# A change to a kernel

A Trainium2 kernel in raw Bass. Each change is traced through the code before it is run; then its result is given, and at the end why.

## The inputs

From the reference program:

~~~python
D_MODEL = 1024
BATCH = 1
SEQ = 256
DEPTH = 2
MIX_WIDTH = D_MODEL
HEAD_DIM = 64
ATTN_WIDTH = D_MODEL // 2
N_Q_HEADS = ATTN_WIDTH // HEAD_DIM
N_KV_HEADS = N_Q_HEADS // 4
KV_WIDTH = N_KV_HEADS * HEAD_DIM
WINDOW = 128
BLOCK = 128
ROPE_THETA = 500000.0
ROPE_DIM = HEAD_DIM // 4
CONV_WIDTH = D_MODEL // 4
CONV_K = 3
POOL_WIDTH = D_MODEL // 4
POOL_WINDOWS = (2, 4, 8, 16)
POOL_GROUP = POOL_WIDTH // len(POOL_WINDOWS)
IN_WIDTH = ATTN_WIDTH + 2 * KV_WIDTH + 3 * CONV_WIDTH + POOL_WIDTH
IN_SPLITS = (ATTN_WIDTH,
             ATTN_WIDTH + KV_WIDTH,
             ATTN_WIDTH + 2 * KV_WIDTH,
             ATTN_WIDTH + 2 * KV_WIDTH + CONV_WIDTH,
             ATTN_WIDTH + 2 * KV_WIDTH + 2 * CONV_WIDTH,
             ATTN_WIDTH + 2 * KV_WIDTH + 3 * CONV_WIDTH)
PEER_HEADS = 8
PEER_NKEYS = 128
PEER_EXPERTS = PEER_NKEYS * PEER_NKEYS
PEER_QDIM = 256
PEER_TOPK = 16
PEER_CHUNK = 128
EPS = 1e-6
MASK_VALUE = -1e30
RMS_EPS = 1e-6
Q_BLOCK = 128
def setup_inputs(seed=0):
    out = dict(first_inputs(seed))
    for name, value in second_inputs(seed + 1).items():
        if name != "x":
            out[name + "_2"] = value
    return out
def setup_inputs(seed=0):
    import zlib
    import numpy as np
    out = dict(_drawn_inputs(seed))
    spreads = {}
    factors = {'norm1_g': 3.192,
     'norm2_g': 20.043,
     'q_norm_g': 8.0,
     'k_norm_g': 8.0,
     'attn_sink': 8.0,
     'mla_q_norm_2': 5.907,
     'mla_kv_norm_2': 2.963,
     'pool_scale': 2.942,
     'rel_bias_2': 3.349,
     'norm_mix_post_2': 6.021,
     'norm_mlp_pre_2': 5.667,
     'norm_mlp_post_2': 6.268,
     'diff_lambda_2': 6.849,
     'diff_subln_2': 8.0}
    for name, (base, spread) in spreads.items():
        noise = np.random.default_rng([zlib.crc32(name.encode()), seed]).standard_normal(out[name].shape)
        drawn = base * np.exp(spread * noise) if base else spread * noise
        out[name] = __import__('jax').numpy.asarray(drawn.astype(out[name].dtype))
    for name, factor in factors.items():
        out[name] = (out[name] * factor).astype(out[name].dtype)
    return out
~~~

## The kernel

This version passes the check below. Parts that the changes do not touch are left out, as marked.

~~~python
from contextlib import ExitStack
import numpy as np
import concourse.bass as bass
from concourse import mybir
F32 = mybir.dt.float32
F32R = mybir.dt.float32r
I32 = mybir.dt.int32
U32 = mybir.dt.uint32
ALU = mybir.AluOpType
ACT = mybir.ActivationFunctionType
X = mybir.AxisListType.X
P = 128
D = 1024
S = 256
T = S // P
KD = D // P
# ... lines 17 to 22 left out
PH, PK = 8, 16
NKEYS = 128
PLACES = 2
HALVES = ((0, 0), (0, 1), (1, 0))
# ... lines 27 to 32 stand in the diff
LQ = NOPE + ROPE2
QR, KVR = 256, 128
# ... lines 35 to 44 left out
ROUND_MAGIC = 1.5 * 2 ** 23
# ... lines 46 to 48 left out
class Ring:
    def __init__(self, full, free, uses, per_full=1):
        self.full, self.free, self.per_full = full, free, per_full
        self.at, self.per, self.base, self.nth = {}, {}, {}, {}
# ... lines 53 to 62 left out
    def buf(self, block, name):
        return self.at[block, name]
# ... lines 65 to 68 left out
    def free_at(self, block, l, name):
        return self.free[self.buf(block, name)], self.count(block, l, name)
    def full_at(self, block, l, name, more=0):
        return self.full[self.buf(block, name)], (self.count(block, l, name) + more) * self.per_full
    def emptied_at(self, block, l, name):
        return self.free[self.buf(block, name)], self.count(block, l, name) + 1
    def full_sem(self, block, name):
        return self.full[self.buf(block, name)]
    def free_sem(self, block, name):
        return self.free[self.buf(block, name)]
class Signal:
    def __init__(self, sem, a=0, b=0, step=1, primed=0):
        self.sem, self.step, self.primed = sem, step, primed
        self.per = {"a": a, "b": b}
        self.base = {"a": 0, "b": DEPTH * a}
    def at(self, block, l, k):
        return self.sem, (self.base[block] + l * self.per[block] + k) * self.step + self.primed
    def two_before(self, block, l, k):
        return self.sem, self.base[block] + l * self.per[block] + k
class Region:
    def __init__(self, tensor, start=0):
        self.t, self.at = tensor, start
    def take(self, *shape):
        n = int(np.prod(shape))
        v = self.t[:, self.at:self.at + n]
        self.at += n
        if len(shape) == 2:
            v = v.rearrange("p (a b) -> p a b", a=shape[0])
        elif len(shape) == 3:
            v = v.rearrange("p (a b c) -> p a b c", a=shape[0], b=shape[1])
        elif len(shape) == 4:
            v = v.rearrange("p (a b c d) -> p a b c d", a=shape[0], b=shape[1], c=shape[2])
        return v
def spread(ap, axis, n):
    v = ap.unsqueeze(axis)
    shape = list(v.shape)
    shape[axis] = n
    return v.broadcast_to(shape)
SLABS_A = [f"in{i}" for i in range(4)] + ["out0", "out1"] + [f"wq{i}" for i in range(4)]
SLABS = {
# ... lines 109 to 137 left out
PACK_AT = {}
# ... lines 139 to 158 left out
def two_blocks(nc, io, out):
    ctx = ExitStack()
    with ctx:
        def sem(name):
            return ctx.enter_context(nc.semaphore(name))
        def sb(name, shape, dt=F32):
            return ctx.enter_context(nc.sbuf_tensor(name, shape, dt))
        acc = ctx.enter_context(nc.psum_tensor("acc", [P, 2, 4, S], F32))
        prob_ps = ctx.enter_context(nc.psum_tensor("prob_ps", [P, 2, 512], F32))
        turn_ps = ctx.enter_context(nc.psum_tensor("turn_ps", [P, 2, 512], F32))
        gate_ps = acc[:].rearrange("p b n s -> p b (n s)")
        y_ps = acc[:].rearrange("p b (n x) s -> p b n (x s)", n=2)
        slabs = Ring([sem("slab_full0"), sem("slab_full1")], [None, None], SLABS, per_full=32)
        accs = Ring([sem("acc_full0"), sem("acc_full1")], [sem("acc_free0"), sem("acc_free1")], ACCS)
        turns = Ring([sem("turn_full0"), sem("turn_full1")], [sem("turn_free0"), sem("turn_free1")], TURNS)
        probs = Ring([sem("prob_full0"), sem("prob_full1")], [sem("prob_free0"), sem("prob_free1")], PROBS)
        consts_in = sem("consts_in")
# ... lines 176 to 179 left out
        piece_in = [sem(f"piece_in{p}") for p in range(4)]
        bias_row_in = sem("bias_row_in")
        ada_used, ada_sum = sem("ada_used"), sem("ada_sum")
        ada_out, ada_kept = sem("ada_out"), sem("ada_kept")
        htr_hi = Signal(sem("htr_hi"), a=1)
# ... lines 185 to 192 left out
        post_gains = Signal(sem("post_gains"), b=3, step=16)
        up_weights = Signal(sem("up_weights"), b=4, step=16)
# ... lines 195 to 198 left out
        pre_gain = Signal(sem("pre_gain"), b=1, step=16)
# ... lines 200 to 206 left out
        sink_exp = Signal(sem("sink_exp"), a=4, b=0)
        conv_ready = Signal(sem("conv_ready"), a=1, b=0)
# ... lines 209 to 216 stand in the diff
        act_rows = Signal(sem("act_rows"), a=S // TOKG)
        gates_full = Signal(sem("gates_full"), a=S // TOKG, primed=2)
# ... lines 219 to 225 left out
        u_in = [Signal(sem(f"u_in{q}"), a=NKEYS // PLACES, step=16) for q in range(PLACES)]
        v_in = [Signal(sem(f"v_in{q}"), a=NKEYS // PLACES, step=16) for q in range(PLACES)]
# ... lines 228 to 242 left out
        t5_out = sem("t5_out")
        t5_skew = sem("t5_skew")
# ... lines 245 to 249 left out
        passed = {e: sem(f"passed_{e}") for e in ("sp", "pe", "dve", "pool")}
        x = sb("x", [P, T, D])
        ident = sb("ident", [P, P])
        iota = sb("iota", [P, P])
        small = sb("small", [P, 1024])
        with ExitStack() as first:
            arena, slab, hT = (first.enter_context(nc.sbuf_tensor(n, shape, F32)) for n, shape in
                               (("arena", [P, ARENA]), ("slab", [P, 2, 4096]), ("hT", [P, KD, S])))
        with ExitStack() as second:
            def half(name, shape, dt=F32R):
                return second.enter_context(nc.sbuf_tensor(name, shape, dt))
            half("beside_gates", [P, NKEYS * S + D + 2 * S], F32)
            hTr = half("hTr", [P, 2, KD, S])
# ... lines 263 to 267 left out
        expert_v = slab[:, 0, 2 * D:4 * D].rearrange("p (q d) -> p q d", q=PLACES)
        sr = Region(small)
# ... lines 270 to 275 stand in the diff
        rden = sr.take(2, 4)
        mx = sr.take(4)
        nm = sr.take(2, 4)
        esink = sr.take(2, 4)
        sinks = sr.take(8)
        dsum = sr.take(16)
# ... lines 282 to 290 left out
        ang, turnsN, redu, absr = sr.take(48), sr.take(48), sr.take(48), sr.take(48)
        turn_keys = sr.take(3, STEP * TOKG)
        second_keys = sr.take(STEP * TOKG)
# ... lines 294 to 299 stand in the diff
        hn = ra.take(T, D)
        z = ra.take(T, D)
# ... lines 302 to 330 left out
        rb = Region(arena, 8192 + 2048)
        scores = rb.take(T, 16, NKEYS)
        pqT = rb.take(2, 4, S)
# ... lines 334 to 346 stand in the diff
        gate2 = rc.take(D)
        ga = rc.take(2, S)
        cbc = rc.take(KD, P)
        keys0, keysT = rc.take(2, P), rc.take(2, P)
        ada_acc = rc.take(2, 512)
        bias_row = rc.take(512)
# ... lines 353 to 365 left out
        bias = rd.take(8, T, S)
# ... lines 367 to 392 left out
        with ExitStack() as third:
            def place(name, *shape, dt=F32R):
                return third.enter_context(nc.sbuf_tensor(name, [P, *shape], dt))
# ... lines 396 to 415 left out
        skewed = r5.take(8, T, S)
# ... lines 417 to 422 left out
        t5_dram = nc.dram_tensor("t5_rows", [8, 512], F32).ap()
# ... lines 424 to 468 left out
            sp.sem_inc(passed["sp"], 1)
# ... lines 470 to 472 left out
        def packed(block, l, name, n=4096, k=None, width=512):
            src = io[f"pack_{block}"][l][:, PACK_AT[block][name]:PACK_AT[block][name] + n]
# ... lines 475 to 478 left out
            src = src.rearrange("p (k n) -> p k n", k=k)
            return [(dst[:, a:a + k // 2], src[:, a:a + k // 2]) for a in (0, k // 2)]
        def ada_piece_in(sp, pieces, row, l, i, p, s):
# ... lines 482 to 484 left out
                    sp.sem_inc(passed["sp"], 1)
# ... lines 486 to 489 left out
            first = i * 4096 + 1024 * p
            cols = slice(first, first + 1024) if isinstance(i, int) else bass.ds(first, 1024)
            sp.dma_start(pieces[:, p], io["pack_a"][l][:, cols].rearrange("p (k n) -> p k n", k=2))\
                .then_inc(piece_in[p], 16)
        def slabs_a(sp, l):
            if l == 0:
                sp.dma_start(cT, io["c_turned"]).then_inc(c_in, 16)
            for i, name in enumerate(SLABS["a"][l]):
# ... lines 498 to 503 left out
                if l == 0:
                    if name == "ada3":
                        sp.dma_start(x[:], io["x"][0].rearrange("(t p) d -> p t d", p=P)).then_inc(x_in, 16)
                        at = PACK_AT["a"]["ada0"]
                        for h in range(2):
# ... lines 509 to 515 stand in the diff
            v = io["peer_v"][l].rearrange("(n p) d -> n p d", p=P)
            sp.wait_ge(*accs.full_at("a", l, "wq2"))
            sp.sem_inc(passed["sp"], 1)
# ... lines 519 to 521 left out
            def next_u(i, q):
                sp.wait_ge(*ut_dve.at("a", l, i - 1))
                sp.sem_inc(passed["sp"], 1)
                sp.dma_start(expert_u[:, q], u[i]).then_inc(u_in[q].sem, 16)
            def next_v(i, q):
                sp.wait_ge(*v_lo.at("a", l, i - 1))
                sp.sem_inc(passed["sp"], 1)
# ... lines 529 to 546 left out
                        sp.sem_inc(passed["sp"], 1)
# ... lines 548 to 562 left out
        def mlp_raw(name, where=slab):
            ks = KD if name.startswith("up") else 4
            v = where[:, slabs.buf("b", name), :]
            return lambda h: v[:, 2048 * h:2048 * h + 2048].rearrange("p (k n) -> p k n", k=ks)
        def mlp_source(name, l):
            src = io["pack_b"][l][:, PACK_AT["b"][name]:PACK_AT["b"][name] + 4096]
# ... lines 569 to 594 left out
                    sp.sem_inc(passed["sp"], 1)
# ... lines 596 to 629 left out
                sp.sem_inc(passed["sp"], 1)
# ... lines 631 to 636 left out
        def _(pe):
# ... lines 638 to 643 left out
            def w8(block, name):
                v = slab_at(name, block).rearrange("p (k n) -> p k n", k=KD)
                return lambda k, a=0, n=512: v[:, k, a:a + n]
# ... lines 647 to 654 left out
            def columns_T(dst, w, lhs, a):
                for k in range(KD):
                    ins = pe.matmul(dst, w(k, a, P), lhs[:, k, :], start=(k == 0), stop=(k == KD - 1))
                return ins
            def gemm_T(block, l, use):
                w = w8(block, use)
                pe.wait_ge(*slabs.full_at(block, l, use))
                pe.wait_ge(*accs.free_at(block, l, use))
                for j in range(4):
                    ins = columns_T(acc[:, accs.buf(block, use), j, :], w, hT, j * P)
                ins.then_inc(accs.full_sem(block, use), 1)
# ... lines 666 to 754 left out
            for l in range(DEPTH):
                def ada_added(s, dst):
                    pe.wait_ge(ada_sum, s + 1)
                    pe.matmul(dst, ones, ada_acc[:, s % 2], start=True, stop=True).then_inc(ada_out, 1)
# ... lines 759 to 852 left out
                pe.wait_ge(*accs.emptied_at("a", l, "pool1"))
                gemm_nat("a", l, "out0", lhs=mixT)
                if l == 0:
                    pe.wait_ge(ada_kept, 4)
                    ada_added(5, prob_ps[:, 0])
                    ada_added(6, prob_ps[:, 1])
# ... lines 859 to 883 stand in the diff
                    pe.wait_ge(t5_skew, 16 * 16)
                    pe.wait_ge(t5_kept, 1)
                    for h in range(8):
                        if h >= 2:
                            pe.wait_ge(t5_done, h - 1)
                        pe.matmul(prob_ps[:, h % 2, :], flip, skewed[:, h].rearrange("p t s -> p (t s)"),
# ... lines 890 to 897 stand in the diff
                pe.wait_ge(*accs.emptied_at("a", l, "s2"))
                pe.wait_ge(*accs.emptied_at("a", l, "s3"))
# ... lines 900 to 911 left out
                pe.wait_ge(*accs.emptied_at("a", l, "s3"))
# ... lines 913 to 923 left out
                def combine(i, m, first=False, last=False):
                    pe.wait_ge(*wt_ready.at("a", l, i + 1))
                    pe.wait_ge(*v_lo.at("a", l, i + 1))
                    for t in range(T):
                        for k, (wh, vh) in enumerate(HALVES):
                            for n in range(2):
                                ins = pe.matmul(y_ps[:, t, n, :], wtr[:, m % 2, wh, t * P:t * P + P],
                                                vr[:, vh, n * 512:n * 512 + 512],
                                                start=first and k == 0, stop=last and k == 2)
                    if last:
                        ins.then_inc(y_full.sem, 1)
# ... lines 935 to 940 stand in the diff
                activations(2, 2)
                combine(1, 1)
                def four(first):
# ... lines 944 to 968 left out
            for l in range(DEPTH):
# ... lines 970 to 1096 left out
                for j in range(8):
                    pe.wait_ge(*u_ready.at("b", l, j + 1))
                    for n in range(GC):
# ... lines 1100 to 1108 left out
                        if j == 7:
                            ins.then_inc(accs.full_sem("b", f"dn{n}"), 1)
# ... lines 1111 to 1115 left out
        def keep_turned(eng, block, l, use, dst, rows=P, n=512):
            eng.wait_ge(*turns.full_at(block, l, use))
            src = turn_ps[0:rows, turns.buf(block, use), 0:n]
            if len(dst.shape) == 3:
                src = src.rearrange("p (k s) -> p k s", k=dst.shape[1])
            copy(eng, dst, src).then_inc(turns.free_sem(block, use), 1)
        def copy(eng, dst, src):
            return eng.copy(dst, src) if eng is nc.scalar else eng.tensor_copy(dst, src)
        def keep_probs(eng, block, l, g, i):
            use = f"pt{g}_{i}"
# ... lines 1126 to 1162 stand in the diff
            def load(sem, dst, src):
                act.dma_start(dst, src).then_inc(sem, 16)
            def wide(row, n):
                return row.unsqueeze(0).broadcast_to([P, n])
            def keep_acc(block, l, use, *pairs):
                act.wait_ge(*accs.full_at(block, l, use))
                for dst, src in pairs[:-1]:
                    act.copy(dst, src)
                act.copy(*pairs[-1]).then_inc(accs.free_sem(block, use), 1)
            def nat(block, use, n=512):
                return acc_nat(accs.buf(block, use), n)
            def whole(block, use):
                return acc[:, accs.buf(block, use)]
# ... lines 1176 to 1193 left out
            act.wait_ge(c_in, 16)
            act.activation(csg, cT, ACT.Exp, scale=-1.0).then_inc(c_exp, 1)
# ... lines 1196 to 1202 stand in the diff
            def small_params(l):
                pr = params.sem
                load(pr, qg, wide(io["q_norm_g"][l], HD))
# ... lines 1206 to 1218 left out
            def ada_copied(s, dst, src):
                act.wait_ge(ada_out, s)
                act.copy(dst, src).then_inc(ada_kept, 1)
            for l in range(DEPTH):
# ... lines 1223 to 1255 left out
                for g in range(4):
                    keep_probs(act, "a", l, g, 0)
                    if g + 2 < 4:
                        act.wait_ge(*turns.full_at("a", l, f"pv{g}"))
# ... lines 1260 to 1264 left out
                if l == 0:
                    for s in (5, 6):
                        ada_copied(s, mod_flat[:, 512 * ADA_ORDER[s]:512 * ADA_ORDER[s] + 512], prob_ps[:, (s - 1) % 2])
                for n in range(GC):
                    x_squares((l, f"x{n}"), [(x[:, t, 512 * n:512 * n + 512], sq[:, n, t:t + 1]) for t in range(T)],
# ... lines 1270 to 1307 stand in the diff
                act.activation(b2, b2, ACT.Exp).then_inc(top_exp.sem, 1)
                keep_turned(act, "a", l, "pairs0", pairsT[:, 0:2])
                act.wait_ge(*turns.emptied_at("a", l, "pairs1"))
                if l == 0:
                    act.wait_ge(t5_saved, 16)
# ... lines 1313 to 1320 left out
                def gates_out(n, j):
                    act.wait_ge(*gates_full.at("a", l, n + 1))
                    src = gate_ps[:, j % 2, :].rearrange("p (q e) -> p e q", q=TOKG)
                    at = bass.ds(n * TOKG, TOKG) if not isinstance(n, int) else slice(n * TOKG, n * TOKG + TOKG)
                    act.copy(G[:, :, at], src).then_inc(gates_kept.sem, 1)
# ... lines 1326 to 1343 left out
                def u_high(i, m, place):
# ... lines 1345 to 1347 left out
                    act.copy(utr[:, m % 2, 0], expert_u[:, m % 2]).then_inc(ut_act.sem, 1)
                def gelu(i, m):
# ... lines 1350 to 1352 left out
                    act.activation(ga[:, m % 2, :], prob_ps[:, m % 2, 0:S], ACT.Gelu).then_inc(gelu_done.sem, 1)
                def v_high(i, m, place):
                    act.wait_ge(*v_in[m % 2].at("a", l, place + 1))
# ... lines 1356 to 1361 stand in the diff
                    u_high(i + 1, i + 1, (i + 1) // 2)
                    gelu(i, i)
# ... lines 1364 to 1369 left out
                if l == DEPTH - 1:
# ... lines 1371 to 1373 left out
                    load(pre_gain.sem, wpre, wide(io["norm_mix_pre_2"][0], D))
# ... lines 1375 to 1406 left out
            for l in range(DEPTH):
# ... lines 1408 to 1548 left out
                for g in range(4):
                    act.wait_ge(*turns.full_at("b", l, f"hm_{g}"))
                    act.copy(hm_r[0][:, 2 * g:2 * g + 2].rearrange("p k s -> p (k s)"),
                             turn_ps[:, turns.buf("b", f"hm_{g}"), :]).then_inc(hm_hi.sem, 1)
                for i in range(16):
                    if i < 15:
                        slab_high(i + 1)
                    if i < 8:
                        use = f"up{i}"
                        act.wait_ge(*accs.full_at("b", l, use))
                        if i >= 2:
                            act.wait_ge(*u_ready.at("b", l, i - 1))
                        act.activation(relu_b[:, i % 2], whole("b", use), ACT.Relu).then_inc(accs.free_sem("b", use), 1)
                for n in range(GC):
                    acc_squares(f"dn{n}", n)
        @block_.gpsimd
        def _(pool):
# ... lines 1566 to 1579 stand in the diff
                with nc.gpsimd.Fori(0, S // TOKG // STEP) as it:
                    nc.gpsimd.tensor_copy(second_keys, pairsT[:, 1, bass.ds(it * (STEP * TOKG), STEP * TOKG)])
                    nc.gpsimd.drain()
                    for j in range(STEP):
                        n = it * STEP + j
                        nc.gpsimd.wait_ge(*gates_full.two_before("a", l, n + 1))
                        nc.gpsimd.sem_inc(passed["pool"], 1)
# ... lines 1587 to 1596 left out
        def _(dve_):
# ... lines 1598 to 1648 left out
            def ada_first(s):
                for p in range(4):
                    if p == 0:
                        if s >= 3:
                            dve.wait_ge(ada_out, s - 2)
                        dve.wait_ge(bias_row_in, 16 * s)
                    ada_piece(s, p, start_pieces, ada_acc[:, s % 2], bias_row)
                dve.drain().then_inc(ada_sum, 1)
# ... lines 1657 to 1695 left out
            def attended(block, l, g):
# ... lines 1697 to 1699 left out
                src = turn_ps[:, turns.buf(block, use), :].rearrange("p (u e) -> p u e", u=4)[:, :, 0:dvw]
# ... lines 1701 to 1703 left out
                elif g < 4:
# ... lines 1705 to 1707 left out
                    dve.tensor_tensor(o4, src, spread(r, 2, dvw), ALU.mult).then_inc(turns.free_sem(block, use), 1)
# ... lines 1709 to 1715 left out
                src = src.rearrange("p (hh t) e -> p hh t e", hh=2)
                r = r.rearrange("p (hh t) -> p hh t", hh=2)
                for hh in range(2):
                    ins = dve.tensor_tensor(dst[:, hh], src[:, hh], spread(r[:, hh], 2, dvw), ALU.mult)
# ... lines 1720 to 1725 stand in the diff
            dve.drain()
            dve.reciprocal(csg, csg)
# ... lines 1728 to 1730 left out
            dve.tensor_copy(cbc, spread(cac, 2, P)).then_inc(c_ready, 1)
            def angles():
                dve.wait_ge(consts_in, 16 * N_CONSTS)
# ... lines 1734 to 1757 left out
            for l in range(DEPTH):
# ... lines 1759 to 1842 left out
                for n in range(GC):
                    use, cols = f"out{n}", slice(512 * n, 512 * n + 512)
                    if l == 0 and n == 0:
                        dve.wait_ge(ada_kept, 6)
                        dve.scalar_tensor_tensor(gain2, mod[:, 4], 1.0, gain2, ALU.add, ALU.mult)
                    dve.wait_ge(*accs.full_at("a", l, use))
                    dve.tensor_tensor(hn[:, :, cols], acc_nat(accs.buf("a", use)), spread(mod[:, 2, cols], 1, T), ALU.mult)\
                        .then_inc(accs.free_sem("a", use), 1)
# ... lines 1851 to 1856 left out
                modulated("a", l, 3, mod[:, 3])
                for g in (1, 3):
# ... lines 1859 to 1865 stand in the diff
                    dve.drain()
                    for s, v, i in rows:
                        dve.max_index(i[:, 0:8], v[:, 0:8], s)
                    dve.drain()
                    for s, v, i in rows:
                        dve.match_replace(s, v[:, 0:8], s, -3.4e38)
                    dve.drain()
                    for s, v, i in rows:
# ... lines 1874 to 1911 stand in the diff
                dve.tensor_reduce(dsum, gflat, X, ALU.add)
                dve.drain()
                dve.reciprocal(dsum, dsum)
                dve.drain()
                dve.tensor_tensor(gflat, gflat, spread(dsum, 2, PK), ALU.mult).then_inc(pairs_ready.sem, 1)
                keep_turned(dve, "a", l, "pairs1", pairsT[:, 2], n=S)
                dve.wait_ge(*turns.emptied_at("a", l, "pairs0"))
                dve.sem_inc(passed["dve"], 1)
                dve.drain()
                with dve.Fori(0, S // TOKG // STEP) as it:
                    dve.tensor_copy(turn_keys, pairsT[:, :, bass.ds(it * (STEP * TOKG), STEP * TOKG)])
# ... lines 1923 to 2168 left out
def constants():
# ... lines 2170 to 2181 left out
    large = 16 + (np.log(nf / np.float32(16)) / np.float32(np.log(64.0)) * np.float32(16)).astype(np.int32)
    bucket = np.where(n < 16, n, np.minimum(large, BUCKETS - 1))
# ... lines 2184 to 2189 stand in the diff
        "k_flip": np.ascontiguousarray(np.eye(P, dtype=np.float32)[::-1]),
        "k_iota": np.broadcast_to(np.arange(P, dtype=np.float32), (P, P)).copy(),
        "k_window": tiles(np.where(np.abs(rel) <= 128, 0.0, NEG)),
        "k_causal": tiles(np.where(rel >= 0, 0.0, NEG)),
# ... lines 2194 to 2200 stand in the diff
    return u.reshape(DEPTH, NKEYS, NKEYS, KD, P).transpose(0, 1, 4, 3, 2).reshape(DEPTH, NKEYS, P, D)
def pack_a(w):
    out = []
    for l in range(DEPTH):
        parts = []
        for name in PACKED["a"]:
            stem, i = name.rstrip("0123456789"), int(name[len(name.rstrip("0123456789")):])
            src = w[{"ada": "w_ada", "in": "w_in", "out": "w_out", "wq": "peer_wq"}[stem]][l]
            parts.append(folded(src[:, 512 * i:512 * i + 512]))
        out.append(np.concatenate(parts, axis=1))
# ... lines 2211 to 2233 left out
        out.append(np.concatenate(parts, axis=1))
# ... lines 2235 to 2237 left out
def kernel(**inputs):
# ... lines 2239 to 2241 left out
    arrays, io = {}, {}
# ... lines 2243 to 2248 left out
    for name, a in {**inputs, **constants()}.items():
        a = np.ascontiguousarray(a)
        arrays[f"in_{name}"] = a
        io[name] = nc.dram_tensor(f"in_{name}", a.shape, mybir.dt.from_np(a.dtype), kind="ExternalInput").ap()
# ... lines 2253 to 2256 left out
~~~

## The check

Each version is built for the chip and then run in the instruction-level simulator with its race detector on. The run must end, and the outputs must be finite and agree with the reference within bounds. A version can fail by a data race, a semaphore race, a deadlock, NaN or inf, wrong values, a read of memory that it has not written, or a refusal by the build. The simulator fills memory that was never written with NaN and refuses most reads of bytes that still belong to an earlier tile. The race detector takes semaphore waits and drains, with what follows from them, as order. Queue order serves between TensorE's matmuls and transposes, except in the row-tile case below; on another engine it does not order a compute instruction's write after an earlier compute instruction's read, whatever the distance. It also counts as data races, when nothing orders them, two engines on one PSUM bank and 32-partition quadrant, reads included; two matmuls from different row tiles of one tiling mode into one bank and quadrant; and two Pool instructions in which different Q7 cores both read or both write the same 16 partitions, the cores being counted from each operand's start partition. A wait on an engine's compute instruction covers its earlier compute instructions. Most reads of SBUF or PSUM bytes last written under another tensor's name are refused, padding included.

## Change 1, to the kernel above

~~~diff
--- before.py
+++ after.py
@@ -27,6 +27,9 @@
 TOKG = 8
 STEP = 4
 POOLQ = 4
+POOLH = 5
+CANDS = 64
+ROWS = ((0, 0, 16), (1, 16, 8), (2, 24, 8), (3, 32, 8), (4, 40, 4), (5, 44, 4), (6, 48, 4), (7, 52, 4))
 ACTQ = 2
 DH, MH, LH = 4, 4, 8
 NOPE, ROPE2, VD = 64, 32, 64
@@ -209,8 +212,12 @@
         mix_ready = Signal(sem("mix_ready"), a=1, b=4)
         top_ready = Signal(sem("top_ready"), a=1)
         top_exp = Signal(sem("top_exp"), a=1)
-        places_ready = Signal(sem("places_ready"), a=3)
-        picked = Signal(sem("picked"), a=3)
+        wq_half, pq_half = Signal(sem("wq_half"), a=4), Signal(sem("pq_half"), a=4)
+        s_half, sk_half = Signal(sem("s_half"), a=4), Signal(sem("sk_half"), a=4)
+        lists_ready = Signal(sem("lists_ready"), a=PH)
+        cand_ready = Signal(sem("cand_ready"), a=PH)
+        places_ready = Signal(sem("places_ready"), a=POOLH)
+        picked = Signal(sem("picked"), a=POOLH)
         pairs_ready = Signal(sem("pairs_ready"), a=2)
         gated_rows = Signal(sem("gated_rows"), a=S // TOKG)
         plain_rows = Signal(sem("plain_rows"), a=S // TOKG)
@@ -270,6 +277,7 @@
         var = sr.take(32)
         rstd = sr.take(32)
         neghalf, freqs = sr.take(32), sr.take(24)
+        row_at, row_part, col_part = sr.take(PK), sr.take(PK), sr.take(PK)
         cosA, sinA = sr.take(T, 8), sr.take(T, 8)
         cosB, sinB = sr.take(T, 16), sr.take(T, 16)
         den = sr.take(2, 4)
@@ -294,6 +302,7 @@
         act_keys = sr.take(STEP * TOKG)
         ones = sr.take(P)
         sq = sr.take(2, T)
+        lead, pool_lead = sr.take(T, PK + 1), sr.take(T, PK + 1)
         assert sr.at <= 1024
         G = Region(arena).take(NKEYS, S)
         ra = Region(arena)
@@ -334,13 +343,11 @@
         top_v = rb.take(T, 2 * PH, PK)
         top_i = rb.take(T, 2 * PH, PK)
         top_f = rb.take(T, 2 * PH, PK)
-        cand = rb.take(T, PH, PK * PK)
+        cand = rb.take(T, PH, CANDS)
         best = rb.take(T, PH, PK)
         best_p = rb.take(T, PH * PK)
-        best_h = rb.take(2, T, PH * PK)
-        best_hf = rb.take(2, T, PH * PK)
-        pick = rb.take(2 * T, 2 * PK * PK)
-        pool_pick = rb.take(2 * T, 2 * PK * PK)
+        pick, pool_pick = rb.take(T, PK * PK), rb.take(T, PK * PK)
+        pick_t, pool_t = rb.take(4 * T, PK), rb.take(4 * T, PK)
         pairs = rb.take(3, T, PH * PK)
         assert rb.at <= NKEYS * S, rb.at
         rc = Region(arena, NKEYS * S)
@@ -509,7 +516,14 @@
                             sp.dma_start(start_w[:, 4 * h:4 * h + 4],
                                          io["pack_a"][0][:, at + 2048 * h:at + 2048 * h + 2048]
                                          .rearrange("p (k n) -> p k n", k=4)).then_inc(start_slab, 16)
-                    for s in {"ada3": (0,), "in1": (1, 2), "in3": (3, 4), "out1": (5, 6, 7), "wq1": (8,)}.get(name, ()):
+                    if name == "wq3":
+                        sp.wait_ge(t5_out, 16)
+                        for h in range(8):
+                            for t in range(T):
+                                sp.dma_start(skewed[:, h, t, :],
+                                             bass.AP(t5_dram.tensor, h * 512 + (P if t == 0 else 0), [[1, P], [1, S]]))\
+                                    .then_inc(t5_skew, 16)
+                    for s in {"ada3": (0,), "in1": (1, 2), "in3": (3, 4), "out1": (5, 6, 7), "wq3": (8,)}.get(name, ()):
                         for p in range(4):
                             ada_piece_in(sp, start_pieces, bias_row, 0, ADA_ORDER[s], p, s)
             u = io["peer_u"][l]
@@ -859,25 +873,42 @@
                 gemm_nat("a", l, "out1", lhs=mixT)
                 turn_halves("a", l, "h2_", 3)
                 wait_turned("a", l, "h2_2", "h2_3", "keys")
-                def route(c):
-                    pe.wait_ge(*accs.emptied_at("a", l, f"wq{c}"))
-                    pe.wait_ge(*accs.free_at("a", l, f"s{c}"))
-                    b = accs.buf("a", f"s{c}")
+                def queries(h):
+                    c, odd = divmod(h, 2)
+                    use = f"wq{c}"
+                    if not odd:
+                        pe.wait_ge(*slabs.full_at("a", l, use))
+                    if not odd and c:
+                        pe.wait_ge(*pq_half.at("a", l, c))
+                    elif c or not odd:
+                        pe.wait_ge(*accs.free_at("a", l, use))
+                    for j in (2 * odd, 2 * odd + 1):
+                        ins = columns_T(acc[:, accs.buf("a", use), j, :], w8("a", use), hT, j * P)
+                    ins.then_inc(accs.full_sem("a", use) if odd else wq_half.sem, 1)
+                def route(h):
+                    c, odd = divmod(h, 2)
+                    use = f"s{c}"
+                    pe.wait_ge(*(accs.emptied_at("a", l, f"wq{c}") if odd else pq_half.at("a", l, c + 1)))
+                    if not odd and c:
+                        pe.wait_ge(*sk_half.at("a", l, c))
+                    elif c or not odd:
+                        pe.wait_ge(*accs.free_at("a", l, use))
                     for t in range(T):
-                        for j in range(4):
-                            ins = pe.matmul(acc[:, b, 2 * t + j // 2, (j % 2) * P:(j % 2) * P + P],
-                                            pqT[:, c % 2, j, t * P:t * P + P], keysT[:, j % 2, :],
+                        for f in range(2):
+                            ins = pe.matmul(acc[:, accs.buf("a", use), 2 * odd + t, f * P:f * P + P],
+                                            pqT[:, c % 2, 2 * odd + f, t * P:t * P + P], keysT[:, f, :],
                                             start=True, stop=True)
-                    ins.then_inc(accs.full_sem("a", f"s{c}"), 1)
-                for c in range(4):
-                    gemm_T("a", l, f"wq{c}")
-                    route(c)
-                    if l == 0 and c == 0:
+                    ins.then_inc(accs.full_sem("a", use) if odd else s_half.sem, 1)
+                queries(0)
+                for h in range(PH):
+                    if h + 1 < PH:
+                        queries(h + 1)
+                    route(h)
+                    if l == 0 and h == 1:
                         pe.wait_ge(ada_kept, 6)
                         ada_added(7, prob_ps[:, 0])
-                        ada_added(8, prob_ps[:, 1])
                         pe.wait_ge(t5_in, 64)
-                        pe.wait_ge(ada_kept, 8)
+                        pe.wait_ge(ada_kept, 7)
                         pe.matmul(prob_ps[0:8, 0, :], relb[0:BUCKETS, :], onehot[0:BUCKETS, :], start=True, stop=True)\
                             .then_inc(t5_row, 1)
                 if l == 0:
@@ -890,8 +921,18 @@
                                   start=True, stop=False)
                         pe.matmul(prob_ps[:, h % 2, :], ident[:], causal_a, start=False, stop=True).then_inc(t5_flip, 1)
                     pe.wait_ge(t5_done, 8)
+                    pe.wait_ge(bias_row_in, 16 * 8)
+                    pe.matmul(prob_ps[:, 0], ones, bias_row, start=True, stop=False)
+                    for p in range(4):
+                        pe.wait_ge(piece_in[p], 8 * 16 + 16)
+                        for k in range(2):
+                            ins = pe.matmul(prob_ps[:, 0], cbc[:, 2 * p + k, :], start_pieces[:, p, k],
+                                            start=False, stop=(p == 3 and k == 1))
+                        ins.then_inc(ada_used, 1)
+                    pe.drain().then_inc(ada_out, 1)
+                    pe.sem_inc(ada_sum, 1)
                 pe.wait_ge(*pairs_ready.at("a", l, 1))
-                pe.wait_ge(*picked.at("a", l, 3))
+                pe.wait_ge(*picked.at("a", l, POOLH))
                 turn("a", l, "pairs0", [pairs[:, i, t, :] for i in range(2) for t in range(T)])
                 pe.wait_ge(*pairs_ready.at("a", l, 2))
                 turn("a", l, "pairs1", [pairs[:, 2, t, :] for t in range(T)])
@@ -935,6 +976,8 @@
                     else:
                         ins.then_inc(v_used.sem, 1)
                 pe.wait_ge(*htr_lo.at("a", l, 1))
+                if l == 0:
+                    pe.wait_ge(ada_kept, 8)
                 activations(0, 0)
                 activations(1, 1)
                 combine(0, 0, first=True)
@@ -1126,37 +1169,42 @@
             eng.wait_ge(*probs.full_at(block, l, use))
             dst = pT_of(block)[:, g % 2, 2 * i:2 * i + 2].rearrange("p u k s -> p (u k s)")
             copy(eng, dst, prob_ps[:, probs.buf(block, use), :]).then_inc(probs.free_sem(block, use), 1)
-        def pick_keys(eng, scratch, c):
-            tf = top_f.rearrange("p t (h f) k -> p t h f k", f=2)
-            io16 = iota[:, 0:PK]
-            ks = slice(2 * c * PK, (2 * c + 2) * PK)
-            p5 = scratch.rearrange("p (f t) (a m) -> p f t a m", f=2, m=PK)
+        def chosen(eng, scratch, at, marks, op, table, dst):
             on_pool = eng is nc.gpsimd
-            for f in range(2):
-                for t in range(T):
-                    eng.tensor_tensor(p5[:, f, t], spread(best_hf[:, f, t, ks], 2, PK), spread(io16, 1, 2 * PK),
-                                      ALU.subtract if on_pool else ALU.is_equal)
+            p4 = scratch.rearrange("p t (k m) -> p t k m", m=PK)
+            eng.tensor_tensor(p4, spread(at, 3, PK), spread(spread(marks, 1, PK), 1, T), ALU.subtract if on_pool else op)
             eng.drain()
             if on_pool:
-                eng.tensor_scalar(scratch, scratch, 0.0, None, ALU.is_equal)
+                eng.tensor_scalar(scratch, scratch, 0.0, None, op)
                 eng.drain()
-            for f in range(2):
-                for t in range(T):
-                    p4 = p5[:, f, t].rearrange("p (h k) m -> p h k m", h=2)
-                    eng.tensor_tensor(p4, p4, spread(tf[:, t, 2 * c:2 * c + 2, f], 2, PK), ALU.mult)
+            eng.tensor_tensor(p4, p4, spread(table, 2, PK), ALU.mult)
             eng.drain()
             if on_pool:
                 for w in (8, 4, 2):
-                    for f in range(2):
-                        for t in range(T):
-                            eng.tensor_tensor(p5[:, f, t, :, 0:w], p5[:, f, t, :, 0:w], p5[:, f, t, :, w:2 * w], ALU.add)
+                    eng.tensor_tensor(p4[:, :, :, 0:w], p4[:, :, :, 0:w], p4[:, :, :, w:2 * w], ALU.add)
                     eng.drain()
-                for f in range(2):
-                    ins = eng.tensor_tensor(pairs[:, f, :, ks], p5[:, f, :, :, 0], p5[:, f, :, :, 1], ALU.add)
-                return ins
-            for f in range(2):
-                ins = eng.tensor_reduce(pairs[:, f, :, ks], p5[:, f], X, ALU.add)
-            return ins
+                return eng.tensor_tensor(dst, p4[:, :, :, 0], p4[:, :, :, 1], ALU.add)
+            return eng.tensor_reduce(dst, p4, X, ALU.add)
+        def pick_keys(eng, scratch, tables, led, h):
+            ks = slice(h * PK, h * PK + PK)
+            at, part, step, where = (tables[:, i * T:i * T + T] for i in range(4))
+            eng.tensor_copy(at, best_p.bitcast(U32)[:, :, ks])
+            eng.tensor_tensor(led[:, :, 1:PK + 1], top_f[:, :, 2 * h], spread(row_part, 1, T), ALU.add)
+            eng.drain()
+            eng.tensor_tensor(step, led[:, :, 1:PK + 1], led[:, :, 0:PK], ALU.subtract)
+            eng.tensor_scalar(part, at, -1.0 / CANDS, None, ALU.mult)
+            eng.drain()
+            chosen(eng, scratch, at, row_at, ALU.is_ge, step, where)
+            eng.drain()
+            eng.tensor_tensor(part, part, where, ALU.add)
+            eng.drain()
+            eng.tensor_scalar(where, part, ROUND_MAGIC, None, ALU.add)
+            eng.drain()
+            eng.tensor_scalar(pairs[:, 0, :, ks], where, ROUND_MAGIC, None, ALU.subtract)
+            eng.drain()
+            eng.tensor_tensor(part, pairs[:, 0, :, ks], part, ALU.subtract)
+            eng.drain()
+            return chosen(eng, scratch, part, col_part, ALU.is_equal, top_f[:, :, 2 * h + 1], pairs[:, 1, :, ks])
         @block_.scalar
         def _(act):
             act = nc.scalar
@@ -1196,7 +1244,7 @@
             act.wait_ge(tiles_clear, 1)
             load(start_bias, bias0[0:1], io["b_ada"][0:1, 0:2048])
             load(gains_in.sem, gain1, wide(io["norm1_g"][0], D))
-            load(consts_in, small[:, 64:120], io["k_small"])
+            load(consts_in, small[:, 64:168], io["k_small"])
             load(consts_in, ident[:], io["k_ident"])
             load(consts_in, posi.bitcast(I32), io["pos_turned"])
             load(consts_in, iota[:], io["k_iota"])
@@ -1270,38 +1318,56 @@
                               sm.rearrange("p a b s -> p (a b s)"))
                 for g in (0, 2):
                     keep_turned(act, "a", l, f"h2_{g}", hT[:, 2 * g:2 * g + 2, :])
-                def wq_kept(c):
-                    keep_acc("a", l, f"wq{c}", (pqT[:, c % 2], whole("a", f"wq{c}")))
-                def s_kept(c):
-                    src = whole("a", f"s{c}").rearrange("p (t x) s -> p t (x s)", t=2)
-                    keep_acc("a", l, f"s{c}", (scores[:, :, 4 * c:4 * c + 4].rearrange("p t b k -> p t (b k)"), src))
+                def wq_kept(h):
+                    c, odd = divmod(h, 2)
+                    use = f"wq{c}"
+                    act.wait_ge(*(accs.full_at("a", l, use) if odd else wq_half.at("a", l, c + 1)))
+                    act.copy(pqT[:, c % 2, 2 * odd:2 * odd + 2], whole("a", use)[:, 2 * odd:2 * odd + 2])\
+                        .then_inc(accs.free_sem("a", use) if odd else pq_half.sem, 1)
+                def s_kept(h):
+                    c, odd = divmod(h, 2)
+                    use = f"s{c}"
+                    act.wait_ge(*(accs.full_at("a", l, use) if odd else s_half.at("a", l, c + 1)))
+                    act.copy(scores[:, :, 2 * h:2 * h + 2].rearrange("p t b k -> p t (b k)"),
+                             whole("a", use)[:, 2 * odd:2 * odd + 2])\
+                        .then_inc(accs.free_sem("a", use) if odd else sk_half.sem, 1)
+                def candidates(h):
+                    act.wait_ge(*lists_ready.at("a", l, h + 1))
+                    act.copy(top_f[:, :, 2 * h:2 * h + 2], top_i.bitcast(U32)[:, :, 2 * h:2 * h + 2])
+                    for t in range(T):
+                        first, second = top_v[:, t, 2 * h], top_v[:, t, 2 * h + 1]
+                        for i, at, n in ROWS:
+                            act.activation(cand[:, t, h, at:at + n], second[:, 0:n], ACT.Identity, bias=first[:, i:i + 1])
+                        ins = act.activation(cand[:, t, h, 56:64], first[:, 8:16], ACT.Identity, bias=second[:, 0:1])
+                    ins.then_inc(cand_ready.sem, 1)
                 if l == 0:
                     load(t5_in, onehot[0:BUCKETS, :], io["k_onehot"])
                     load(t5_in, relb[0:BUCKETS, :], io["rel_bias_2"])
                     load(t5_in, flip, io["k_flip"])
                     load(t5_in, causal_a, io["k_causal"].rearrange("p t s -> p (t s)"))
-                for c in range(4):
-                    wq_kept(c)
-                    s_kept(c)
-                    if l == 0 and c == 0:
-                        for s in (7, 8):
-                            ada_copied(s, gate2[:, 512 * (s - 7):512 * (s - 7) + 512], prob_ps[:, (s - 1) % 2])
+                wq_kept(0)
+                for h in range(PH):
+                    if h + 1 < PH:
+                        wq_kept(h + 1)
+                    s_kept(h)
+                    if l == 0 and h == 1:
+                        ada_copied(7, gate2[:, 0:512], prob_ps[:, 0])
                         act.wait_ge(t5_row, 1)
                         act.copy(t5row[0:8, :], prob_ps[0:8, 0, :]).then_inc(t5_kept, 1)
                         act.wait_ge(t5_kept, 1)
                         load(t5_out, t5_dram, t5row[0:8, :])
-                    if l == 0 and c == 1:
-                        act.wait_ge(t5_out, 16)
-                        for h in range(8):
-                            for t in range(T):
-                                load(t5_skew, skewed[:, h, t, :],
-                                     bass.AP(t5_dram.tensor, h * 512 + (P if t == 0 else 0), [[1, P], [1, S]]))
+                    if h:
+                        candidates(h - 1)
                 if l == 0:
                     for h in range(8):
+                        if h == 3:
+                            candidates(PH - 1)
                         act.wait_ge(t5_flip, h + 1)
                         act.copy(skewed[:, h].rearrange("p t s -> p (t s)"), prob_ps[:, h % 2, :]).then_inc(t5_done, 1)
                     act.wait_ge(t5_done, 8)
                     load(t5_saved, bias_dram, skewed.rearrange("p h t s -> p (h t s)"))
+                else:
+                    candidates(PH - 1)
                 act.copy(hTr[:, 0], hT[:]).then_inc(htr_hi.sem, 1)
                 act.wait_ge(*top_ready.at("a", l, 1))
                 b2 = pairs[:, 2].rearrange("p t k -> p (t k)")
@@ -1356,6 +1422,8 @@
                     if not (isinstance(i, int) and i == 0):
                         act.wait_ge(*v_used.at("a", l, i))
                     act.copy(vr[:, 0], expert_v[:, m % 2]).then_inc(v_hi.sem, 1)
+                if l == 0:
+                    ada_copied(8, gate2[:, 512:1024], prob_ps[:, 0])
                 u_high(0, 0, 0)
                 act.wait_ge(*htr_lo.at("a", l, 1))
                 for i in range(3):
@@ -1566,14 +1634,15 @@
             def inverse_roots(block, l, k, n):
                 nc.gpsimd.wait_ge(*var_ready.at(block, l, k))
                 nc.gpsimd.tensor_tensor(rstd[:, 0:n], var[:, 0:n], neghalf[:, 0:n], ALU.pow).then_inc(rstd_ready.sem, 1)
+            nc.gpsimd.memset(pool_lead, 0.0)
             nc.gpsimd.wait_ge(consts_in, 16 * N_CONSTS)
             for l in range(DEPTH):
                 for k, n in enumerate((T, T * QKH, T)):
                     inverse_roots("a", l, k + 1, n)
-                for c in range(3):
-                    nc.gpsimd.wait_ge(*places_ready.at("a", l, c + 1))
+                for h in range(POOLH):
+                    nc.gpsimd.wait_ge(*places_ready.at("a", l, h + 1))
                     nc.gpsimd.sem_inc(passed["pool"], 1)
-                    pick_keys(nc.gpsimd, pool_pick, c).then_inc(picked.sem, 1)
+                    pick_keys(nc.gpsimd, pool_pick, pool_t, pool_lead, h).then_inc(picked.sem, 1)
                     nc.gpsimd.drain()
                 nc.gpsimd.wait_ge(*turns.emptied_at("a", l, "pairs0"))
                 nc.gpsimd.sem_inc(passed["pool"], 1)
@@ -1720,6 +1789,7 @@
                 ins.then_inc(turns.free_sem(block, use), 1)
             dve.memset(bias0, 0.0)
             dve.memset(bias_row, 0.0)
+            dve.memset(lead, 0.0)
             dve.memset(ones, 1.0).then_inc(tiles_clear, 1)
             dve.wait_ge(c_exp, 1)
             dve.tensor_scalar(csg, csg, 1.0, None, ALU.add)
@@ -1859,7 +1929,6 @@
                     keep_turned(dve, "a", l, f"h2_{g}", hT[:, 2 * g:2 * g + 2, :])
                 if l == 0:
                     ada_first(7)
-                    ada_first(8)
                 def best16(rows):
                     for s, v, i in rows:
                         dve.max(v[:, 0:8], s)
@@ -1874,38 +1943,35 @@
                         dve.max(v[:, 8:16], s)
                     dve.drain()
                     for s, v, i in rows:
-                        dve.max_index(i[:, 8:16], v[:, 8:16], s)
-                    dve.drain()
+                        ins = dve.max_index(i[:, 8:16], v[:, 8:16], s)
+                    return ins
                 bu, tu = best_p.bitcast(U32), top_i.bitcast(U32)
-                bh = best_h.bitcast(U32)
-                tv = top_v.rearrange("p t (h f) k -> p t h f k", f=2)
-                for c in range(4):
-                    lists, hs, ks = range(4 * c, 4 * c + 4), range(2 * c, 2 * c + 2), slice(2 * c * PK, (2 * c + 2) * PK)
-                    dve.wait_ge(*accs.emptied_at("a", l, f"s{c}"))
+                def lists(h):
+                    c, odd = divmod(h, 2)
+                    dve.wait_ge(*(accs.emptied_at("a", l, f"s{c}") if odd else sk_half.at("a", l, c + 1)))
                     dve.sem_inc(passed["dve"], 1)
-                    best16([(scores[:, t, b], top_v[:, t, b], tu[:, t, b]) for t in range(T) for b in lists])
-                    for t in range(T):
-                        dve.tensor_copy(top_f[:, t, 4 * c:4 * c + 4], tu[:, t, 4 * c:4 * c + 4])
-                        for h in hs:
-                            dve.tensor_tensor(cand[:, t, h].rearrange("p (i j) -> p i j", i=PK),
-                                              spread(tv[:, t, h, 0], 2, PK), spread(tv[:, t, h, 1], 1, PK), ALU.add)
-                    dve.drain()
-                    best16([(cand[:, t, h], best[:, t, h], bu[:, t, h * PK:(h + 1) * PK]) for t in range(T) for h in hs])
-                    dve.tensor_scalar(bh[:, 0, :, ks], bu[:, :, ks], 4, None, ALU.logical_shift_right)
-                    dve.tensor_scalar(bh[:, 1, :, ks], bu[:, :, ks], 15, None, ALU.bitwise_and)
-                    dve.drain()
-                    for f in range(2):
-                        ins = dve.tensor_copy(best_hf[:, f, :, ks], bh[:, f, :, ks])
-                    if c < 3:
+                    best16([(scores[:, t, b], top_v[:, t, b], tu[:, t, b]) for t in range(T) for b in (2 * h, 2 * h + 1)])\
+                        .then_inc(lists_ready.sem, 1)
+                def best_of(h):
+                    dve.wait_ge(*cand_ready.at("a", l, h + 1))
+                    dve.sem_inc(passed["dve"], 1)
+                    ins = best16([(cand[:, t, h], best[:, t, h], bu[:, t, h * PK:(h + 1) * PK]) for t in range(T)])
+                    if h < POOLH:
                         ins.then_inc(places_ready.sem, 1)
-                        continue
-                    dve.drain()
-                    ins = pick_keys(dve, pick, c)
-                ins.then_inc(pairs_ready.sem, 1)
+                lists(0)
+                for h in range(1, PH):
+                    lists(h)
+                    best_of(h - 1)
+                    if h > POOLH:
+                        dve.drain()
+                        pick_keys(dve, pick, pick_t, lead, h - 1)
+                best_of(PH - 1)
+                dve.drain()
                 bflat = best.rearrange("p t h k -> p (t h) k")
                 gflat = pairs[:, 2].rearrange("p t (h k) -> p (t h) k", k=PK)
                 dve.tensor_tensor(gflat, bflat, bflat[:, :, 0:1].broadcast_to([P, T * PH, PK]), ALU.subtract)\
                     .then_inc(top_ready.sem, 1)
+                pick_keys(dve, pick, pick_t, lead, PH - 1).then_inc(pairs_ready.sem, 1)
                 dve.wait_ge(*htr_hi.at("a", l, 1))
                 dve.tensor_tensor(hTr[:, 1], hT[:], hTr[:, 0].bitcast(F32), ALU.subtract).then_inc(htr_lo.sem, 1)
                 dve.wait_ge(*top_exp.at("a", l, 1))
@@ -2184,6 +2250,7 @@
     onehot = np.zeros((BUCKETS, 512), np.float32)
     for r in range(511):
         onehot[bucket[max(255 - r, 0)], r] = 1.0
+    row_at = np.array([at for _, at, _ in ROWS] + list(range(56, 64)), np.float32)
     lam = [0.8 - 0.6 * np.exp(-0.3 * l) for l in range(DEPTH)]
     return {
         "k_ident": np.eye(P, dtype=np.float32),
@@ -2194,7 +2261,8 @@
         "k_pool": np.ascontiguousarray(pool.reshape(T, P, 4 * S).transpose(1, 0, 2)).reshape(P, T * 4 * S),
         "k_onehot": onehot,
         "k_small": np.tile(np.concatenate([np.full(32, -0.5), 500000.0 ** (-np.arange(0, 16, 2) / 16),
-                                           10000.0 ** (-np.arange(16) * 2.0 / 32)]).astype(np.float32), (P, 1)),
+                                           10000.0 ** (-np.arange(16) * 2.0 / 32), row_at, row_at / CANDS,
+                                           np.arange(PK) / CANDS]).astype(np.float32), (P, 1)),
         "k_lam": np.array([[v, 1.0 - v] for v in lam], np.float32),
     }
 def turned_blocks(u):
~~~

### Trace

1. Hunks in order.
   - Constants `POOLH=5`, `CANDS=64`, `ROWS`.
   - Signals `wq_half`, `pq_half`, `s_half`, `sk_half` (a=4), `lists_ready`, `cand_ready` (a=8), `places_ready`, `picked` (a=5).
   - `small` gains `row_at`, `row_part`, `col_part` (48 words) and `lead`, `pool_lead` (34 each).
   - `cand` shrinks to 64 per head, and `pick`, `pool_pick` shrink too; new `pick_t`, `pool_t`.
   - SP: skewed loads at "wq3"; ada piece 8 moved to "wq3".
   - PE: `queries`/`route` per head; ada 8 computed into `prob_ps[:,0]` after t5; `picked` count 5; a wait `ada_kept, 8` before activations.
   - `chosen`/`pick_keys` rewritten. `k_small` is 104 words wide, loaded into `small[:, 64:168]`.
   - ACT: half keeps, `candidates`, `ada_copied(8)` later.
   - Pool: five heads, memset of `pool_lead`. DVE: memset `lead`, `lists`/`best_of`, `ada_first(8)` removed.

2. Selection mathematics. A pair (i,j) of two sorted lists can be in the best 16 only if (i+1)(j+1) <= 16. Row 0 needs 16, row 1 needs 8, row 2 needs 5, row 3 needs 4, row 4 needs 3, rows 5 to 7 need 2, rows 8 to 15 need 1. `ROWS` gives 16, 8, 8, 8, 4, 4, 4, 4, and slots 56:64 hold rows 8..15 with column 0. The total is 16+24+16+8=64, all covered. Starts 0, 16, 24, 32, 40, 44, 48, 52 are contiguous, so every cand word is written.

3. Decoding. `row_at` = [0,16,24,32,40,44,48,52,56..63], 16 long. `is_ge` marks rows started at or before `at`; the sum of `step` (differences of led) over them telescopes to led[r+1]-led[0] = top_f0[r] + row_at[r]/64. `led[0]` is the memset zero.
   - `part` = -at/64 + key + row_at[r]/64 = key - col/64. Rounding to nearest gives key while col/64 <= 15/64 < 0.5. Then `part = pairs0 - part` = col/64, compared to `col_part` = m/64, exact. Multiples of 1/64 below 256 are exact in fp32, and so are the differences.
   - Columns reach 15 at most. For rows 8..15 col is 0. The result is the second key index, `top_f[:, :, 2h+1]`. Correct.
   - MAGIC is added in one instruction writing fp32 and subtracted in the next, so rounding occurs.

4. Pool form of `is_ge`: subtract `at - marks`, then `tensor_scalar(scratch, 0.0, op)`. `at - row_at >= 0` is the same test. For `is_equal`, part - col_part is exactly zero when equal. The tree 8, 4, 2 then the final pair covers 16. In place `p4[..., 0:w] += p4[..., w:2w]` has distinct halves.

5. Shapes. `tables[:, i*T:i*T+T]` is [P,2,16]; `pick_t` is (8,16). `spread(at,3,PK)` is [P,2,16,16]; `spread(spread(marks,1,PK),1,T)` is [P,2,16,16] with marks last. In the row stage `table`=step [P,2,16], `spread(table,2,PK)` varies with m. Good. `scratch` is [P,T,256], rearranged to t,k,m. `row_part` [P,16] spread at axis 1 gives [P,2,16], matching `top_f[:, :, 2*h]`.
   Four dims including partition throughout. `tensor_scalar(scratch...)` is contiguous.

6. `small` layout. `row_at` follows `neghalf, freqs` (32+24=56, columns 64:120), so `row_at`, `row_part`, `col_part` sit at 120:168 and the load to 64:168 is 104 words = 32+8+16+48. This requires `neghalf` at 64, which the old load of 64:120 confirms. The added words are 48+68 = 116. `assert sr.at <= 1024` guards it; the total cannot be formed because lines are left out. Visible: mean-like parts to 64, 104, then cos/sin 32+64, 16+4.. , ang 192, turn_keys 96, second_keys and others about 32 each, ones 128. Approximately 880 plus hidden lines; no sign of excess.

7. Does the arena fit? cand drops from 2·8·256=4096 to 1024 words; old picks were 4·512·2=4096, now 1024+256; best_h, best_hf are gone. It shrinks.

8. First `queries(0)`: waits slab, `accs.free_at` wq0, writes quarters 0 and 1 (f32 256 words each: 1 KiB, so j=0,1 share one 2 KiB bank; j=2,3 the next). Half boundaries are therefore bank boundaries. ACT reads the even half (bank A) while PE writes the odd half (bank B): no bank conflict. `route` writes index 2*odd+t, with f in 128-column halves: odd uses the second bank too. `start=True` in shared banks only clears bits; no accumulating group is open across another, since columns_T finishes j before j+1.

9. Reuse of accs buffers. wq and s alternate, presumably wq on one buffer and s on the other: with order wq0,s0,wq1,s1 over two buffers, wq is always buffer b, s the other. `queries(2)` (c=1, even) writes bank A of wq buffer: needs `pq_half` c=1, which ACT's copy of head 0 gave. It overwrites bank A after ACT read it: ordered. Odd `queries(3)`: `accs.free_at("wq1")`, i.e. wq0 fully freed by the odd copy: right. The `not odd and c` wait is absolute across layers by `.at("a", l, c)`. `queries(1)`: `elif c or not odd` is False, so no acc wait; covered by head 0's free_at on the same PE queue. Same for s: `route(0)` free_at s0; `route(1)` none; `route(2)` sk_half 1; `route(3)` free_at s1.
   Ring layout of free semantics: counts of frees per buffer increase by one per use, at the odd copy. Full count increments at the odd matmul. Consistent.

10. Slab reuse. Are slab releases tied to accs full? SP waits `accs.full_at("a", l, "wq2")` etc.; full now comes after the odd columns, which complete after the even ones. `queries(2c+1)` on the odd half waits no slab, but PE already waited it at even. Good.

11. pqT reuse: `pqT[:, c%2, ...]` written for head h by ACT `wq_kept(h)`; readers are `route(h-4)`. For h=4 (c=2): ACT waits wq_half 3, incremented by queries(4), which PE issues after route(2) and before route(3). PE order: q0,q1,r0,q2,r1,q3,r2,q4,r3. r0 precedes q4, and a wait on q4's last matmul covers r0. h=5 writes c%2=0 odd half; reader r1 precedes q5. Ordered.

12. ACT/PE progress. ACT: wq0, wq1, s0, wq2, s1, [ada7, t5row], cand0, wq3, s2, cand1... PE: q0,q1,r0,q2,r1, then at h==1 waits `ada_kept,6`, ada_added(7), waits ada_kept 7, t5 row; ACT at h==1 after s_kept(1) does ada 7. ACT wq_kept(2) precedes, needs q2, done before r1. ada_added(7) waits `ada_sum 8`, DVE `ada_first(7)` before lists. Inside it, s=7 waits ada_out 5: supplied. ACT `candidates(0)` waits lists_ready 1: DVE lists(0) needs sk_half 1, given by s_kept(0). Then lists(1) needs emptied s0: s_kept(1), before candidates(0). DVE best_of(0) needs cand_ready 1. candidates(1) occurs at h=2 after s_kept(2), needs lists 2. OK. DVE lists(2) needs sk_half 2 = s_kept(2), given before candidates(1). best_of(1) follows. No cycle.

13. Does DVE's `ada_first(7)` need bias_row_in 16*7 with pieces from SP at "out1" (5,6,7)? Unchanged. Piece 8 is at "wq3": `ada_piece_in` has hidden waits, likely `ada_used` for earlier pieces and for bias_row. DVE uses pieces of 7, incrementing ada_used hidden. PE computes 8 with `ada_used` inc per p, and `ada_sum` incremented by a PE `sem_inc` to reach 9.

14. SP at "wq3": waits `t5_out, 16`, ACT load at h==1. Is this before or after the wq3 slab load? The snippet sits after the slab load (the lines `if l == 0: if name == "ada3"` follow it). If wq3's slab load is issued first, SP blocks only later. wq3's slab load needs wq1's buffer, PE's queries(3), which PE issues after t5row matmul: no dependence on SP blocked items since wq2 was issued earlier. After skew loads, piece 8. ACT's t5row store needs t5_in loads: own queue. No cycle.
    `skewed` is under tensor of `r5`, the region's overlap: who used those bytes? Formerly ACT loaded it after c==1; now SP. The WAR order for the previous bytes: r5 begins where? The r5 lines are left out. SP knows t5_out 16, hence ACT's progress to h==1, plus `wq3`'s slab wait. Formerly ACT at c==1 end had seen s1 and wq1. Now SP wait: t5_out 16 implies ACT past s_kept(1), hence PE r1. The next layer's other uses are not altered.

15. Does skewed overlap pieces in arena? `bias_row` and `cbc` are in rc beyond G at NKEYS*S; with `start_pieces` they must survive to the late ada 8. `start_pieces` place is hidden. PE now reads `start_pieces`, `cbc`, `bias_row` after t5_done 8. Later overwrites: uTr, hTr, the `second` and `third` tensors. `half("beside_gates", [NKEYS*S + D + 2*S])` covers G, gate2 and ga. `hTr` follows at rc offset D+2S, which is exactly `cbc` = rc.take(KD,P) and then keys0, keysT, ada_acc, bias_row! hTr [2,KD,S] = 4096 words covers cbc (1024), keys (512), ada_acc(1024), bias_row(512).
    ACT writes `hTr[:, 0]` (2048 words: cbc, keys0, keysT, first half of ada_acc; more precisely 1024+256+256+512) after `t5_saved` load issue. Does anything order that write after PE's ada 8 matmuls reading `cbc`? ACT's last wait before `act.copy(hTr[:, 0], hT[:])` is `t5_done, 8` and `candidates(7)`. PE's ada 8 matmuls come after `pe.wait_ge(t5_done, 8)`. So ACT writes hTr[:,0] with no wait on PE's reading of cbc. `htr_hi` copy waits nothing more. But is rc really the base matching? rc = Region(arena, NKEYS*S), gate2 = take(D), ga = take(2,S): D+2S, equal to beside_gates' tail `D + 2 * S`. And `first` tensors were released, `second` allocated from the same start: arena at the start, so hTr begins at arena + NKEYS*S + D + 2S, which is cbc.

16. Could lines 353-365 or hidden ones move things? `cbc = rc.take(KD, P)` directly follows `ga`. The stack reallocates from where `first` began, since gate2 and ga are deliberately preserved by "beside_gates". So hTr's first word is cbc's. In the old code, the last reader of cbc was DVE's `ada_first(8)`? ACT had ada_copied(8) in c==0, ordered. keysT is read by PE route(7), and ACT waits on emptied/full s3 itself: ordered.

17. Is there an incidental order? ACT in l==0: `h==7` wait `t5_flip 8` then t5_done; PE ada 8 waits t5_done 8, set by ACT's last copy. ACT proceeds at once to `act.wait_ge(t5_done, 8)`, load, `hTr` copy. PE simultaneously waits and reads `cbc` across eight matmuls. Nothing orders. Also PE would read bytes last written under hTr's name, spoiling values; the timing decides. The accesses overlap: cbc's 1024 words are written by the first half of the copy. PE also waits on bias and piece 8, issued by SP earlier.

18. Likewise DVE's `hTr[:, 1]` write covers `bias_row` (offset 2048+512) after `htr_hi`; DVE reaches it after `pick_keys`, and nothing waits on PE's `ada_out 9`. `ada_copied(8)` on ACT comes only before `u_high(0,0,0)`. The same kind of fault.

19. Remaining places. WAR on `scratch`: chosen's reads are drained before the next write. Pool reuse ends in `drain`. DVE `pick_keys` for h-1=5, then lists next; `pick` rewritten for head 6 after several drains. ACT `candidates` writes new cand per head: no reuse within a layer. DVE `lists(h)` returns without drain before `best_of`, but distinct bytes, with internal drains. `ada_copied(8)` waits `ada_out, 8`, supplied by the seventh to eighth increments if s counts from 1; the drain inc makes it 8, as ada 7 made it 7. Fine. prob_ps[:,0] is guarded by `ada_kept 8` on PE.

20. Weighing: everything in the head pipeline closes; the late ada 8 reads `cbc` and `bias_row` where hTr now lives, with no order against ACT's copy. The forecast is a data race on the cbc/hTr bytes. The alternative is a refused stale read if hTr is written first, which would be reported as G; a race detector sees the pair either way.

Verdict before the run: it fails with a data race (chance of passing: 12 in 100).

### Result

The version read memory that it had not written, or went out of bounds.

~~~text
RuntimeError: Attempt to read data for sbuf tensor arena (id: 10) accessed memory that's potentially conflicting with
  - hTr (line 267, 
~~~

## Trying a fix

Steps 15 to 18 found this. The message names `arena` (id: 10) as the tensor read and `hTr` as the conflict, at its line 267; there it is cut. The read is likely `cbc` or `bias_row` in the late piece 8, after the unguarded `hTr` write.

~~~diff
--- before.py
+++ after.py
@@ -1367,4 +1367,5 @@
                     act.wait_ge(t5_done, 8)
                     load(t5_saved, bias_dram, skewed.rearrange("p h t s -> p (h t s)"))
+                    ada_copied(8, gate2[:, 512:1024], prob_ps[:, 0])
                 else:
                     candidates(PH - 1)
@@ -1423,6 +1424,4 @@
                         act.wait_ge(*v_used.at("a", l, i))
                     act.copy(vr[:, 0], expert_v[:, m % 2]).then_inc(v_hi.sem, 1)
-                if l == 0:
-                    ada_copied(8, gate2[:, 512:1024], prob_ps[:, 0])
                 u_high(0, 0, 0)
                 act.wait_ge(*htr_lo.at("a", l, 1))
~~~

`ada_copied(8)` waits for `ada_out` 8, raised by the drain after PE's last reading matmul, before ACT writes `hTr[:, 0]`; DVE's `hTr[:, 1]` follows through `htr_hi`. The counts stay the same. PE needs only `t5_done` 8, already given by ACT, and SP's piece 8, so no cycle shows. The risks are the left-out place of `start_pieces`, which may meet another new tensor or `skewed`, and any fault that the refused read hid. Chance of passing: 77 in 100.

The patched version passed the check.

The run confirms that the wait on `ada_out` 8 closes the refused read and that no second fault stood behind it in the simulator; the patched version was not run on a chip. It does not show which operand was refused. This cures the fault. It gives up the overlap of piece 8 on PE with ACT's `hTr[:, 0]` copy. A bare `act.wait_ge(ada_out, 8)` there, with `ada_copied(8, ...)` left late, would also order the pair.

## Why change 1 failed

The rule comes from the check: most reads are refused once their bytes were last written under another tensor's name. Before the change, `ada_copied(8, ...)` stood on ACT at `c == 0`, ahead of the `hTr` copy in ACT's own program, and its wait for `ada_out` 8 covered the work behind that piece.

A chip would be exposed to the same overwrite and a wrong `gate2` half: the Trainium skill's architecture overview says engines synchronize only through semaphores.

The trace in hindsight. Steps 15 to 18 found the missing order; the forecast went wrong in step 20. It said "a race detector sees the pair either way", without asking which check stops the run first. The printed code leans to the stale read: ACT needs only its own `t5_done` before issuing the copy, while PE first waits `bias_row_in` and `piece_in[p]` and runs the `bias_row` matmul. Step 17 had even noted that PE could read bytes under `hTr`'s name, then left it to "the timing decides".

Step 16 offered DVE's `ada_first(8)` as the old last reader of `cbc`; the printed lines do not show that DVE reads `cbc`. What they show for piece 8 is `ada_acc` summed by DVE, `ada_added(8, ...)` on PE, and `ada_copied` on ACT.

Step 18's count "`ada_out 9`" is false: `ada_copied(8, ...)` waits for 8 and, as step 19 says, PE's drain brings `ada_out` to 8; it is `ada_sum` that reaches 9.

To carry over. When a computation is moved later in a kernel whose tensors reuse freed space, compute the offsets of its operands and find what orders the new tensor's writes to those bytes behind the reads. If nothing does and the writer is ready first, the stale-read refusal can come before a race report, as here.
